# A change to a kernel

A Trainium2 kernel in raw Bass. Each change is traced through the code before it is run; then its result is given, and at the end why.

## The inputs

From the reference program:

~~~python
D_MODEL = 1024
BATCH = 1
SEQ = 512
DEPTH = 2
N_A = DEPTH // 2
N_B = DEPTH - N_A
POOL_WINDOWS = (2, 4, 8, 16)
POOL_GROUPS = len(POOL_WINDOWS)
GROUP_W = D_MODEL // POOL_GROUPS
MLA_HEADS = 8
QK_NOPE = 128
QK_ROPE = 64
V_HEAD = 128
Q_RANK = 768
KV_RANK = 256
ROPE_THETA = 10000.0
ATTN_SCALE = 1.0 / math.sqrt(QK_NOPE + QK_ROPE)
Q_BLOCK = 128
PEER_HEADS = 8
N_KEYS = 128
N_EXPERTS = N_KEYS * N_KEYS
PEER_TOPK = 16
PEER_DQ = 256
PEER_DHALF = PEER_DQ // 2
TOKEN_CHUNK = 128
PLE_DIM = 256
EPS = 1e-6
kernel_name = 'yoco_pool_mla_peer_ple_trunk'
_drawn_inputs = setup_inputs
def setup_inputs(seed: int = 0) -> dict:
    key = jax.random.key(seed)
    ks = jax.random.split(key, 24)
    f32 = jnp.float32
    def nrm(k, shape, fan_in):
        return jax.random.normal(k, shape, f32) * (fan_in ** -0.5)
    def gain(k, shape):
        return 1.0 + 0.02 * jax.random.normal(k, shape, f32)
    D = D_MODEL
    return {
        'x': jax.random.normal(ks[0], (BATCH, SEQ, D), f32),
        'p': jax.random.normal(ks[1], (DEPTH, BATCH, SEQ, PLE_DIM), f32),
        'positions': jax.random.randint(ks[2], (BATCH, 1), 0, 1024, jnp.int32) + jnp.arange(SEQ, dtype=jnp.int32)[None, :],
        'mix_norm': gain(ks[3], (DEPTH, D)),
        'ffn_norm': gain(ks[4], (DEPTH, D)),
        'pool_w': nrm(ks[5], (N_A, POOL_GROUPS, GROUP_W, GROUP_W), GROUP_W),
        'pool_scale': gain(ks[6], (N_A, D)),
        'kv_in_norm': gain(ks[7], (D,)),
        'w_dkv': nrm(ks[8], (D, KV_RANK + QK_ROPE), D),
        'kv_norm': gain(ks[9], (KV_RANK,)),
        'w_ukv': nrm(ks[10], (KV_RANK, MLA_HEADS * (QK_NOPE + V_HEAD)), KV_RANK),
        'w_dq': nrm(ks[11], (N_B, D, Q_RANK), D),
        'q_norm': gain(ks[12], (N_B, Q_RANK)),
        'w_uq': nrm(ks[13], (N_B, Q_RANK, MLA_HEADS * (QK_NOPE + QK_ROPE)), Q_RANK),
        'w_o': nrm(ks[14], (N_B, MLA_HEADS * V_HEAD, D), MLA_HEADS * V_HEAD),
        'peer_wq': nrm(ks[15], (DEPTH, D, PEER_HEADS * PEER_DQ), D),
        'peer_keys': nrm(ks[16], (DEPTH, PEER_HEADS, 2, N_KEYS, PEER_DHALF), PEER_DHALF),
        'peer_u': nrm(ks[17], (DEPTH, N_EXPERTS, D), D),
        'peer_v': nrm(ks[18], (DEPTH, N_EXPERTS, D), PEER_HEADS),
        'ple_norm': gain(ks[19], (DEPTH, D)),
        'ple_wg': nrm(ks[20], (DEPTH, D, D), D),
        'ple_wp': nrm(ks[21], (DEPTH, PLE_DIM, D), PLE_DIM),
        'final_norm': gain(ks[22], (D,)),
    }
def setup_inputs(seed=0):
    import zlib
    import numpy as np
    out = dict(_drawn_inputs(seed))
    spreads = {}
    factors = {'kv_in_norm': 8.0, 'kv_norm': 7.98, 'q_norm': 8.0, 'ple_norm': 7.437, 'final_norm': 2.819}
    for name, (base, spread) in spreads.items():
        noise = np.random.default_rng([zlib.crc32(name.encode()), seed]).standard_normal(out[name].shape)
        drawn = base * np.exp(spread * noise) if base else spread * noise
        out[name] = __import__('jax').numpy.asarray(drawn.astype(out[name].dtype))
    for name, factor in factors.items():
        out[name] = (out[name] * factor).astype(out[name].dtype)
    return out
~~~

## The kernel

This version passes the check below. Parts that the changes do not touch are left out, as marked.

~~~python
import numpy as np
import concourse.bass as bass
from concourse import mybir
from contextlib import ExitStack
F32 = mybir.dt.float32
BF16 = mybir.dt.bfloat16
I32 = mybir.dt.int32
U32 = mybir.dt.uint32
ALU = mybir.AluOpType
ACT = mybir.ActivationFunctionType
AX = mybir.AxisListType.X
P = 128
S, D, DEPTH = 512, 1024, 2
NC = S // P
DB = D // P
PAIRS = DEPTH * NC
WINDOWS = (2, 4, 8, 16)
GW = D // len(WINDOWS)
H, NOPE, ROPE, VH = 8, 128, 64, 128
HEAD_PAIRS = H // 2
HALF = ROPE // 2
QR, KVR = 768, 256
SCALE = 1.0 / float(np.sqrt(NOPE + ROPE))
PH, TOPK = 8, 16
KSEL = PH * TOPK
# ... lines 26 to 30 left out
PIECE = 2048
GROUP = 2
SLOTS = 8
# ... lines 34 to 36 left out
STEP = "step"
# ... lines 38 to 53 left out
C_WIDTH = C_EPS + 1
FULL_ROWS, SHORT = 4, 4
# ... lines 56 to 64 stand in the diff
    return stages_of(["enorm", "gates", "add"], g0, n)
def residual(g):
    return stages_of(["residual"], g, 1)
def ask_first(g0, n):
    return stages_of(["fnorm", "asks0"], g0, n) + rank(g0, 0)
def ask_second(g0, n):
    return stages_of(["asks1"], g0, n)
def keys_values(g0):
    return stages_of(["latent", "keys", "dq", "uq"], g0, 2)
# ... lines 74 to 82 stand in the diff
    residual(2) + attention(4) + ask_first(4, 2),
    residual(3) + ask_second(4, 2) + embed(2, 2) + keys_values(6),
    residual(4) + attention(6) + ask_first(6, 2),
    residual(5) + ask_second(6, 2) + embed(4, 2),
# ... lines 87 to 93 stand in the diff
    rank(4, 1) + rank(5, 0) + rank(5, 1),
    [],
# ... lines 96 to 98 left out
END = residual(7) + embed(7, 1)
SCHEDULE = START + [st for beside, step in zip(BESIDE, STEPS) for st in beside + step] + END
# ... lines 101 to 105 left out
PARTS = {
    "pool": lambda g, n: [3] + [6, 6] * n + [3],
    "fnorm": lambda g, n: [4] + [4] * n + [2],
    "trig": lambda g, n: [6, 0],
    "asks0": lambda g, n: [5 * n] + [6 * n] * 3 + [4 * n] * 2,
# ... lines 111 to 116 stand in the diff
    "add": lambda g, n: [5 * n, 4, 1, 1],
    "latent": lambda g, n: [2, 4, 5, 10, 4, 3, 2],
# ... lines 119 to 124 left out
}
def incs(stage, g0, n):
# ... lines 127 to 135 stand in the diff
        "uq": dict(m_copied=1, b_copied=1),
        "uqp": dict(m_copied=1, b_copied=1, t_filled=n, t_copied=n),
# ... lines 138 to 146 left out
def totals():
    count, at = {}, {}
    for st in SCHEDULE:
        at[st[:2]] = dict(count)
        for name, n in incs(*st).items():
            count[name] = count.get(name, 0) + n
# ... lines 153 to 160 stand in the diff
PIECES = {}
for _stage, _g, _n in SCHEDULE:
# ... lines 163 to 169 left out
def homes():
    found, ringed, first = [], [], {}
    for (name, g0, i), n in PIECES.items():
# ... lines 173 to 179 left out
        else:
            r = len(ringed)
            found.append(("ring", r % RING, r // RING, ringed[r - RING] if r >= RING else None, False))
# ... lines 183 to 197 stand in the diff
        placed[at].append(("beside", st, part))
    return placed
def run_between(stages, gather, close_pair=None):
    running, spread = {}, {"main": None, "beside": None}
    def step(lane):
        if spread[lane]:
            (stage, g0, n), part = spread[lane]
            ended = next(running[stage, g0, n], "ended")
            if ended != STEP:
                assert part < len(PARTS[stage](g0, n)) - 1 or ended == "ended", (stage, part)
                spread[lane] = None
# ... lines 209 to 211 left out
    def begin(lane, st, part):
        finish("main")
        if lane == "beside":
            finish("beside")
        stage, g0, n = st
        if stage in stages:
            if part == 0:
                running[st] = stages[stage](g0, n)
            spread[lane] = st, part
            step(lane)
    def run_all(sts):
        for st in sts:
# ... lines 224 to 230 stand in the diff
            for lane, st, part in parts:
                begin(lane, st, part)
# ... lines 233 to 241 left out
def trunk(nc, consts, pools, gcols, gains, positions, x, pT, uv, weights, keys, out):
    ctx = ExitStack()
    with ctx:
        def sb(name, shape, dt=F32):
            return ctx.enter_context(nc.sbuf_tensor(name, shape, dt))
        def sem(name):
            return ctx.enter_context(nc.semaphore(name))
        W2 = GROUP * P
        X = sb("X", [P, NC, D])
        KV = sb("KV", [P, 2 * NC * D])
# ... lines 252 to 260 stand in the diff
        gc = sb("gc", [P, G_WIDTH])
        gain = sb("gain", [P, D])
        HP = sb("HP", [P, HPB, D])
        A = sb("A", [P, 2, D])
        TT = sb("TT", [P, DB, W2])
        TU = sb("TU", [P, DB, W2])
        SC = sb("SC", [P, PIECE])
        SD = sb("SD", [P, PIECE])
# ... lines 269 to 273 left out
        rstd = sb("rstd", [P, TOTAL["normed"]])
# ... lines 275 to 286 left out
        best = sb("best", [P, PH, TOPK])
        pos_u = sb("pos_u", [P, PH, TOPK], U32)
        half_f = sb("half_f", [P, 2, KSEL])
        shifted = sb("shifted", [P, PH, TOPK])
# ... lines 291 to 293 left out
        nmax = sb("nmax", [P, NC * H])
        asum = sb("asum", [P, NC * H])
# ... lines 296 to 301 stand in the diff
        inv = cst[:, C_INV:C_INV + HALF]
        eps = cst[:, C_EPS:C_EPS + 1]
# ... lines 304 to 306 left out
        M = ps("M", D)
        T = ps("T", D)
# ... lines 309 to 314 stand in the diff
        ckvT = SD[:, 640:640 + 2 * W2].rearrange(blocks, b=2)
        qpe = [SD[:, 512 * i:512 * (i + 1)] for i in range(2)]
        rtmp = SD[:, 1536:2048]
        QT = TU
        QPT = A[0:ROPE, :, :].rearrange("p a (b t) -> p (a b) t", t=W2)
        keysT = TU[:, :, :].rearrange("p k (a t) -> p (k a) t", t=P)
        prob = SC[:, :].rearrange("p (k e s) -> p k e s", k=2, e=2)
        probT = SD[:, 0:D].rearrange("p (e s) -> p e s", e=2)
        adiag = SD[:, D:D + 2 * P].rearrange("p (e t) -> p e t", e=2)
# ... lines 324 to 330 stand in the diff
                    "slot": [sem(f"slot_loaded{i}") for i in range(SLOTS)]}
        keys_loaded = sem("keys_loaded")
        pt_loaded = sem("pt_loaded")
        gain_loaded = sem("gain_loaded")
        weights_used = sem("weights_used")
        normed = sem("normed")
        hat_ready, hp_ready, x_ready = sem("hat_ready"), sem("hp_ready"), sem("x_ready")
        t_filled = sem("t_filled")
        t_copied, m_copied, b_copied = sem("t_copied"), sem("m_copied"), sem("b_copied")
        squared, mixed, pooled = sem("squared"), sem("mixed"), sem("pooled")
# ... lines 341 to 343 left out
        gate_shifted, gate_exped = sem("gate_shifted"), sem("gate_exped")
        idx_ready, gate_ready = sem("idx_ready"), sem("gate_ready")
        rows_loaded = [sem(f"rows_loaded{i}") for i in range(SLOTS)]
        dotted, gelued, weighted, diag_ready = sem("dotted"), sem("gelued"), sem("weighted"), sem("diag_ready")
        pe_added, dve_added = sem("pe_added"), sem("dve_added")
        out_ready, out_stored = sem("out_ready"), sem("out_stored")
        dve_steps = sem("dve_steps")
        trig_shifted, trig_done = sem("trig_shifted"), sem("trig_done")
        copied = (m_copied, b_copied)
        def used(name, g0, i):
# ... lines 354 to 369 stand in the diff
                if name == "ple_wp":
                    width, c = size["add", g0] * P, g0 % NC
                    if groups:
                        sp.wait_ge(weights_used, last_wp)
                    sp.dma_start(pt[:, :, 0:width], pT[g0 // NC, :, :, c * P:c * P + width]).then_inc(pt_loaded, 16)
                    groups, last_wp = groups + 1, n + 1
                where, h, loads, had, there = HOMES[n]
                if where == "ring" and had is not None:
                    sp.wait_ge(weights_used, had + 1)
                if where == "KV" and not there and i == 0:
                    next_ffn = NC + 2 if name == "ple_wg" else g0
                    sp.wait_ge(x_ready, before("x_ready", "fnorm", next_ffn))
                if not there:
# ... lines 383 to 407 stand in the diff
                            pool.wait_ge(weights_used, s - FIRST_SLOT + 1)
                    elif on_dve(n - SLOTS):
                        pool.wait_ge(dve_added, adds_on_dve(n - SLOTS))
                    else:
                        pool.wait_ge(pe_added, adds_on_pe(n - SLOTS))
# ... lines 413 to 417 left out
        def _(pe):
# ... lines 419 to 422 left out
            def transposes(src, n, width=P, at=0):
                for b in range(n):
                    last = nc.tensor.transpose(T[0:width, at + b * P:at + (b + 1) * P],
                                               src[:, b * width:(b + 1) * width], ident)
                return last
# ... lines 428 to 432 left out
            def products(g0, n, name, pieces, lhsT, kb, cols, at=lambda i: i * 256):
                for i in pieces:
                    wp = piece(name, g0, i)
                    for ch in range(n):
                        if ch:
                            yield STEP
                        last = product(MB[ch][:, at(i):at(i) + cols], lhsT, ch, wp, kb, cols)
                    last.then_inc(weights_used, 1)
# ... lines 441 to 444 left out
            def pool_stage(g0, n):
                for i in range(n):
# ... lines 447 to 452 stand in the diff
                        wnd = b // 2
                        dst = T[:, b * P:(b + 1) * P]
# ... lines 455 to 457 left out
                        last = nc.tensor.matmul(dst, hpool[:, g % 2, b * P:(b + 1) * P],
                                                poolm[:, 1 if g else 0, wnd, :], start=(g == 0), stop=True)
                    last.then_inc(t_filled, 1)
                    yield
                    pe.wait_ge(t_copied, before("t_copied", "pool", g0) + i + 1)
                    if i:
                        pe.wait_ge(x_ready, before("x_ready", "pool", g0) + i)
                    else:
                        wait_mb("pool", g0, 1)
# ... lines 467 to 477 stand in the diff
                    pe.wait_ge(t_copied, before("t_copied", "fnorm", g0) + i)
                    transposes(HP[:, (g0 + i) % HPB, :], DB).then_inc(t_filled, 1)
            def asks_stage(half, g0, n):
                stage, width = f"asks{half}", n * P
                def queries(p):
                    dst, name = ((B, "b_copied"), (M, "m_copied"))[p % 2]
# ... lines 484 to 669 left out
            def gather(n):
# ... lines 671 to 674 left out
                if n == mine[0] and g:
                    pe.wait_ge(x_ready, before("x_ready", "residual", g - 1) + 1)
                s = k % SLOTS
                pe.wait_ge(diag_ready, adds_on_pe(n))
                for half in range(2):
                    last = nc.tensor.matmul(acc[:, half * 512:half * 512 + 512],
                                            diag[adds_on_pe(n) % DIAGS][:],
                                            slot[s][:, D + half * 512:D + half * 512 + 512],
# ... lines 683 to 689 stand in the diff
            def norm(stage, g0, src, width, i=0):
# ... lines 691 to 694 left out
                nc.scalar.activation(rms[:, n:n + 1], ss[:, n:n + 1], ACT.Sqrt, bias=eps, scale=1.0 / width
# ... lines 696 to 715 stand in the diff
                    nc.scalar.activation(TT[:, :, i * P:(i + 1) * P], T[:, :].rearrange(blocks, t=P), ACT.Copy
                                         ).then_inc(t_copied, 1)
            def asks_stage(half, g0, n):
                stage = f"asks{half}"
                for p in range(4):
                    yield
                    act.wait_ge(weights_used, used("wq", g0, 4 * half + p))
                    if p >= 2:
                        act.wait_ge(t_filled, before("t_filled", stage, g0) + p - 1)
                    nc.scalar.activation(asked[:, p % 2, :, 0:n * P],
                                         (B, M)[p % 2][:, :].rearrange("p (e t) -> p e t", e=2)[:, :, 0:n * P],
                                         ACT.Copy).then_inc((b_copied, m_copied)[p % 2], 1)
            def trig_stage(g, n):
# ... lines 729 to 740 stand in the diff
                    norm("latent", g0, X[:, (g0 + i) % NC, :], D, i)
# ... lines 742 to 820 left out
            def add_stage(g0, n):
                yield
                yield
                if g0 >= NC:
                    for i in range(n):
                        act.wait_ge(x_ready, before("x_ready", "add", g0) + i + 1)
                        norm("add", g0, X[:, (g0 + i) % NC, :], D, i)
                    yield
                    for i in range(n):
                        c = (g0 + i) % NC
                        act.wait_ge(out_ready, c + 1)
# ... lines 832 to 845 stand in the diff
                nc.scalar.activation(w[:, s:s + 1], act_a[:, s:s + 1], ACT.Copy, scale=gate[:, g % HPB, k:k + 1]
                                     ).then_inc(weighted, 1)
                if not on_dve(n):
                    act.wait_ge(weighted, n + 1)
# ... lines 850 to 855 stand in the diff
        @block.vector
        def _(dve):
            steps = [0]
            def step(ins):
                ins.then_inc(dve_steps, 1)
                steps[0] += 1
            def settle():
                dve.wait_ge(dve_steps, steps[0])
            def reciprocal_rms(stage, g0, i=0):
                n = norm_number(stage, g0, i)
                dve.wait_ge(normed, n + 1)
# ... lines 867 to 869 left out
            def columns(at, n):
                return gc[:, at:at + n].unsqueeze(2).broadcast_to([P, n, P])
            def pool_stage(g0, n):
                def mix(i):
                    g = g0 + i
# ... lines 875 to 890 stand in the diff
                mix(0)
                for i in range(n):
                    yield
# ... lines 894 to 910 stand in the diff
                step(nc.vector.max(tops[:, 0:8], values))
                settle()
                step(nc.vector.match_replace(left, tops[:, 0:8], values, LOW))
                step(nc.vector.max_index(places[:, 0:8], tops[:, 0:8], values))
                settle()
                step(nc.vector.max(tops[:, 8:16], left))
                settle()
                return nc.vector.max_index(places[:, 8:16], tops[:, 8:16], left)
            def asks_stage(half, g0, n):
                stage = f"asks{half}"
                yield
                for p in range(4):
                    yield
                    dve.wait_ge(t_filled, before("t_filled", stage, g0) + p + 1)
                    j = p % 2
                    for r in range(2 * n):
# ... lines 927 to 929 left out
                        if r < 2 * n - 1:
# ... lines 931 to 941 stand in the diff
                    place[:, :].unsqueeze(1).broadcast_to([P, 2 * nh, TOPK]), ALU.bitwise_or))
                cand = SC[:, 0:nh * CANDS].rearrange("p (h c) -> p h c", h=nh)
                left = SC[:, D:D + nh * CANDS].rearrange("p (h c) -> p h c", h=nh)
                for rows, cols, at in ((slice(0, FULL_ROWS), TOPK, slice(0, FULL)),
                                       (slice(FULL_ROWS, TOPK), SHORT, slice(FULL, CANDS))):
                    count = rows.stop - rows.start
                    step(nc.vector.tensor_tensor(
                        cand[:, :, at].rearrange("p h (i j) -> p h i j", j=cols),
                        top[:, i, hs, 0, rows].unsqueeze(3).broadcast_to([P, nh, count, cols]),
# ... lines 951 to 995 stand in the diff
                step(nc.vector.reduce_sum(gsum[:, hs], shifted[:, hs, :], axis=AX))
# ... lines 997 to 999 left out
                nc.vector.tensor_tensor(gate[:, g % HPB, ks].rearrange("p (h k) -> p h k", h=nh), shifted[:, hs, :],
# ... lines 1001 to 1006 stand in the diff
                magic = float(np.float32(1.5 * 2 ** 23))
# ... lines 1008 to 1166 left out
            def add_stage(g0, n):
                yield
                dve.wait_ge(weights_used, used("ple_wp", g0, 0))
                for i in range(n):
                    name = ("m_copied", "b_copied")[i]
                    dve.wait_ge(copied[i], before(name, "add", g0))
                    nc.vector.tensor_tensor(A[:, i, :], A[:, i, :], MB[i][:, :], ALU.mult).then_inc(copied[i], 1)
                    yield STEP
                for i in range(n):
                    c, name = (g0 + i) % NC, ("m_copied", "b_copied")[i]
                    dve.wait_ge(copied[i], before(name, "add", g0) + 1)
                    nc.vector.tensor_tensor(X[:, c, :], X[:, c, :], A[:, i, :], ALU.add).then_inc(x_ready, 1)
                    if i < n - 1:
                        yield STEP
                if g0 >= NC:
# ... lines 1182 to 1188 stand in the diff
                        nc.vector.scalar_tensor_tensor(outs[c], X[:, c, :], r, gain[:, :], ALU.mult, ALU.mult
# ... lines 1190 to 1196 stand in the diff
            def add_late():
                while late:
# ... lines 1199 to 1203 left out
                    nc.vector.scalar_tensor_tensor(Xc, slot[s][:, D:2 * D], w[:, s:s + 1], Xc,
                                                   ALU.mult, ALU.add).then_inc(dve_added, 1)
            def gather(n):
# ... lines 1207 to 1209 left out
                nc.vector.tensor_tensor_reduce(
                    out=slot[s][:, 0:D], in0=slot[s][:, 0:D], in1=HP[:, g % HPB, :], scale=1.0, scalar=0.0,
                    op0=ALU.mult, op1=ALU.add, accum_out=a[:, s:s + 1]).then_inc(dotted, 1)
# ... lines 1213 to 1215 left out
            def close_pair(g):
                add_late()
# ... lines 1218 to 1224 stand in the diff
    c = np.zeros((P, C_WIDTH), np.float32)
    c[:, C_IDENT:C_IDENT + P] = np.eye(P)
# ... lines 1227 to 1230 left out
    pools = np.zeros((P, 3, len(WINDOWS), P), np.float32)
# ... lines 1232 to 1243 left out
def kernel(x, p, positions, mix_norm, ffn_norm, pool_w, pool_scale, kv_in_norm, w_dkv, kv_norm, w_ukv,
# ... lines 1245 to 1248 left out
     w_o, peer_wq, peer_keys, peer_u, peer_v, ple_norm, ple_wg, ple_wp, final_norm) = (
        np.asarray(v) for v in (
            x, p, positions, mix_norm, ffn_norm, pool_w, pool_scale, kv_in_norm, w_dkv, kv_norm, w_ukv, w_dq, q_norm,
            w_uq, w_o, peer_wq, peer_keys, peer_u, peer_v, ple_norm, ple_wg, ple_wp, final_norm))
    consts, pools = shape_constants()
    arrays = {
# ... lines 1255 to 1262 stand in the diff
    }
    for l in range(DEPTH):
# ... lines 1265 to 1296 left out
~~~

## The check

Each version is built for the chip and then run in the instruction-level simulator with its race detector on. The run must end, and the outputs must be finite and agree with the reference within bounds. A version can fail by a data race, a semaphore race, a deadlock, NaN or inf, wrong values, a read of memory that it has not written, or a refusal by the build. The simulator fills memory that was never written with NaN and refuses most reads of bytes that still belong to an earlier tile.

## Change 1, to the kernel above

~~~diff
--- before.py
+++ after.py
@@ -56,9 +56,15 @@
 FULL = FULL_ROWS * TOPK
 CANDS = FULL + (TOPK - FULL_ROWS) * SHORT
 G_KV, G_MIX1, G_PLE, G_CKV, G_Q = 0, DB, 2 * DB, 4 * DB, 4 * DB + KVR // P
-G_WIDTH = G_Q + QR // P
+G_MIX0 = G_Q + QR // P
+G_FFN0 = G_MIX0 + DB
+G_WIDTH = G_FFN0 + DB
 def stages_of(names, g0, n):
     return [(name, g0, n) for name in names]
+RANKS = {"rank0": (0, 4), "rank1": (4, 4), "rank_a": (0, 1), "rank_b": (1, 1), "rank_c": (2, 2)}
+def ranks_of(g):
+    names = ("rank_a", "rank_b", "rank_c", "rank1") if g == 0 else ("rank0", "rank1")
+    return {RANKS[name][0] * TOPK: name for name in names}
 def rank(g, half):
     return stages_of([f"rank{half}"], g, 1)
 def embed(g0, n):
@@ -74,9 +80,9 @@
 def attention(g0):
     return (stages_of(["uqp"], g0, 2) + stages_of(["heads"], g0, 1) + stages_of(["heads"], g0 + 1, 1) +
             stages_of(["wo"], g0, 2))
-START = stages_of(["pool"], 0, 1) + ask_first(0, 1)
+START = stages_of(["pool", "fnorm", "asks0", "rank_a"], 0, 1)
 STEPS = [
-    (ask_second(0, 1) + stages_of(["pool"], 1, 1) + stages_of(["pool"], 2, 2) + ask_first(1, 1) +
+    (ask_second(0, 1) + stages_of(["pool"], 1, 3) + ask_first(1, 1) +
      stages_of(["trig"], 0, 1)),
     residual(0) + ask_second(1, 1) + ask_first(2, 2),
     residual(1) + ask_second(2, 2) + embed(0, 2) + keys_values(4),
@@ -87,7 +93,7 @@
     residual(6) + embed(6, 1),
 ]
 BESIDE = [
-    rank(0, 1),
+    stages_of(["rank_b", "rank_c"], 0, 1) + rank(0, 1),
     rank(1, 1),
     rank(2, 1) + rank(3, 0) + rank(3, 1),
     [],
@@ -111,6 +117,9 @@
     "asks1": lambda g, n: [5 * n] + [6 * n] * 3 + [3 * n] * 2,
     "rank0": lambda g, n: [10, 10],
     "rank1": lambda g, n: [10, 10],
+    "rank_a": lambda g, n: [3, 3],
+    "rank_b": lambda g, n: [3, 3],
+    "rank_c": lambda g, n: [5, 5],
     "residual": lambda g, n: [2, 0],
     "enorm": lambda g, n: [4] + [4] * n + [2],
     "gates": lambda g, n: [5 * n] * 4 + [2],
@@ -127,9 +136,8 @@
     second = 1 if n == 2 else 0
     return {
         "pool": dict(normed=n, t_filled=n, t_copied=n, x_ready=n, pooled=n - 1),
-        "fnorm": dict(normed=n, hp_ready=n, t_filled=n, t_copied=n),
-        "rank0": dict(idx_ready=1),
-        "rank1": dict(idx_ready=1),
+        "fnorm": dict(normed=n, hp_ready=n, t_filled=n if g0 else 2, t_copied=n if g0 else 2),
+        **{name: dict(idx_ready=1) for name in RANKS},
         "latent": dict(normed=2 * n, hat_ready=n, t_filled=n + 1, t_copied=n + 1, m_copied=1, b_copied=1),
         "keys": dict(m_copied=2, b_copied=2),
         "dq": dict(normed=n, m_copied=1, b_copied=1, t_filled=n, t_copied=n),
@@ -153,8 +161,8 @@
     return at, count
 AT, TOTAL = totals()
 EMBED_GROUPS = [g0 for s, g0, n in SCHEDULE if s == "enorm"]
-KEY_GROUPS = [g0 for i, (s, g0, n) in enumerate(SCHEDULE) if s == "asks0" and any(
-    t in ("pool", "latent") for t, _, _ in SCHEDULE[max([0] + [j for j in range(i) if SCHEDULE[j][0] == "asks0"]):i])]
+KEY_GROUPS = [g0 for i, (s, g0, n) in enumerate(SCHEDULE) if s == "asks0" and (g0 == 0 or any(
+    t == "latent" for t, _, _ in SCHEDULE[max([0] + [j for j in range(i) if SCHEDULE[j][0] == "asks0"]):i]))]
 PLACE = {g0 + i: i for s, g0, n in SCHEDULE if s == "fnorm" for i in range(n)}
 def before(name, stage, g0):
     return AT[stage, g0].get(name, 0)
@@ -183,15 +191,24 @@
             ringed.append(n)
     return found
 HOMES = homes()
+STARTED = 3
+START_PARTS = [(st, part) for st in START
+               for part in range(STARTED if st[0] == "asks0" else len(PARTS[st[0]](*st[1:])))]
+LATER = [(0, "main", "asks0", 3), (2, "beside", "rank_b", 0), (3, "beside", "rank_b", 1), (5, "main", "asks0", 4),
+         (8, "main", "asks0", 5), (10, "beside", "rank_c", 0), (13, "beside", "rank_c", 1)]
 def placed_parts(g):
     placed, done = [[] for _ in range(KSEL)], 0
     begin, last = DVE_HEAD - 1, KSEL - 18
+    if g == 0:
+        begin = LATER[-1][0]
+        for at, lane, name, part in LATER:
+            placed[at].append((lane, (name, 0, 1), part))
     total = max(PACE * last, sum(sum(PARTS[st[0]](*st[1:])) for st in STEPS[g]))
     for st in STEPS[g]:
         for part, share in enumerate(PARTS[st[0]](*st[1:])):
             placed[begin + int(done * (last - begin) / total)].append(("main", st, part))
             done += share
-    beside = [(st, part) for st in BESIDE[g] for part in range(len(PARTS[st[0]](*st[1:])))]
+    beside = [(st, part) for st in BESIDE[g] if st[0] not in ("rank_b", "rank_c") for part in range(len(PARTS[st[0]](*st[1:])))]
     for i, (st, part) in enumerate(beside):
         first = 2 + max(u for u in range(KSEL) if any(s[0] == "asks1" for _, s, _ in placed[u]))
         at = first + 8 * i if i < 2 else first + 18 + (i - 2) * (last - 10 - first - 18) // 3
@@ -224,7 +241,8 @@
             for part in range(len(PARTS[st[0]](*st[1:]))):
                 begin("main", st, part)
         finish("main")
-    run_all(START)
+    for st, part in START_PARTS:
+        begin("main", st, part)
     for g in range(PAIRS):
         for k, parts in enumerate(placed_parts(g)):
             began = [lane for lane, _, _ in parts]
@@ -252,9 +270,8 @@
         KT = KV[:, 0:NC * D].rearrange("p (h s) -> p h s", h=H)
         V = KV[:, NC * D:2 * NC * D].rearrange("p (c d) -> p c d", c=NC)
         poolm = KV[:, 0:12 * P].rearrange("p (k w t) -> p k w t", k=3, w=4)
-        mix_gain = KV[:, 12 * P:12 * P + D]
-        pool_scale = KV[:, 12 * P + D:12 * P + 2 * D]
-        hpool = KV[:, 12 * P + 2 * D:12 * P + 4 * D].rearrange("p (i d) -> p i d", i=2)
+        pool_scale = KV[:, 12 * P:12 * P + D]
+        hpool = KV[:, 12 * P + D:12 * P + 3 * D].rearrange("p (i d) -> p i d", i=2)
         KPE = sb("KPE", [ROPE, S])
         cs = sb("cs", [P, 2, NC, HALF])
         cst = sb("cst", [P, C_WIDTH])
@@ -296,6 +313,7 @@
         arec = sb("arec", [P, NC * H])
         pos_i = sb("pos_i", [P, NC], I32)
         pos_f = sb("pos_f", [P, NC])
+        rooted = sb("rooted", [P, 1])
         ident = cst[:, C_IDENT:C_IDENT + P]
         mask = cst[:, C_MASK:C_MASK + P]
         iota = cst[:, C_IOTA:C_IOTA + TOPK]
@@ -309,6 +327,7 @@
         B = ps("B", D)
         MB = (M, B)
         blocks = "p (b t) -> p b t"
+        TP = TT[:, :, P:2 * P]
         asked = A[:, :, :].rearrange("p a (q t) -> p a q t", q=4)[:, :, 0:2, :]
         ckv = [SD[:, 320 * i:320 * i + KVR] for i in range(2)]
         kpe = [SD[:, 320 * i + KVR:320 * (i + 1)] for i in range(2)]
@@ -324,7 +343,10 @@
         wanted = half_f[:, :, KSEL // 2:KSEL].bitcast(U32)
         apart = SC[:, :].bitcast(U32)
         outs = [TU[:, 4 * i:4 * i + 4, :].rearrange("p b t -> p (b t)") for i in range(2)] + [SD[:, 0:D], SD[:, D:2 * D]]
-        cst_loaded, const_loaded, late_loaded = sem("cst_loaded"), sem("const_loaded"), sem("late_loaded")
+        cst_loaded, cols_loaded, scale_loaded = sem("cst_loaded"), sem("cols_loaded"), sem("scale_loaded")
+        pools_loaded, positions_loaded, one_ready = sem("pools_loaded"), sem("positions_loaded"), sem("one_ready")
+        later_pools_loaded = sem("later_pools_loaded")
+        half_pooled, half_ready = sem("half_pooled"), sem("half_ready")
         x_loaded = [sem(f"x_loaded{c}") for c in range(NC)]
         w_loaded = {"ring": [sem(f"ring_loaded{i}") for i in range(RING)],
                     "KV": [sem(f"kept_loaded{i}") for i in range(4)],
@@ -354,16 +376,13 @@
             return PIECES[name, g0, i] + 1
         def norm_number(stage, g0, i=0):
             return before("normed", stage, g0) + i
-        CONSTS, LATE = 2, 4
         block = ctx.enter_context(nc.Block())
         @block.sync
         def _(sp):
             sp.dma_start(X[:, 0, :], x[0:P, :]).then_inc(x_loaded[0], 16)
             sp.dma_start(cst[:], consts).then_inc(cst_loaded, 16)
-            sp.dma_start(mix_gain, gains[0:1, :].broadcast_to([P, D])).then_inc(const_loaded, 16)
-            sp.dma_start(KV[:, 0:12 * P], pools).then_inc(const_loaded, 16)
-            late_constants = ((pool_scale, gains[1:2, :].broadcast_to([P, D])), (gain[:], gains[2:3, :].broadcast_to([P, D])),
-                              (gc[:], gcols), (pos_i[:], positions))
+            sp.dma_start(KV[:, 0:4 * P], pools[:, 0:4 * P]).then_inc(pools_loaded, 16)
+            sp.dma_start(gc[:], gcols).then_inc(cols_loaded, 16)
             groups = 0
             for (name, g0, i), n in PIECES.items():
                 size = {st[:2]: st[2] for st in SCHEDULE}
@@ -383,25 +402,29 @@
                     src = weights[name, g0 // NC][i]
                     sp.dma_start(places[where][h][:, 0:src.shape[1]], src).then_inc(w_loaded[where][h], 16)
                 if n == 0:
-                    for dst, values in late_constants:
-                        sp.dma_start(dst, values).then_inc(late_loaded, 16)
-                if name == "wq" and i == 1 and g0 in KEY_GROUPS:
-                    sp.wait_ge(x_ready, before("x_ready", "fnorm", g0))
+                    sp.dma_start(pool_scale, gains[0:1, :].broadcast_to([P, D])).then_inc(scale_loaded, 16)
+                if name == "wq" and i == (1 if g0 else 0) and g0 in KEY_GROUPS:
+                    if g0:
+                        sp.wait_ge(x_ready, before("x_ready", "fnorm", g0))
                     sp.dma_start(TU[:, :, :], keys[g0 // NC]).then_inc(keys_loaded, 16)
+                    if g0 == 0:
+                        sp.dma_start(gain[:], gains[1:2, :].broadcast_to([P, D])).then_inc(gain_loaded, 16)
                 if n == FIRST_PIECES - 1:
+                    sp.dma_start(KV[:, 4 * P:12 * P], pools[:, 4 * P:12 * P]).then_inc(later_pools_loaded, 16)
+                    sp.dma_start(pos_i[:], positions).then_inc(positions_loaded, 16)
                     for c in range(1, NC):
                         sp.dma_start(X[:, c, :], x[c * P:(c + 1) * P, :]).then_inc(x_loaded[c], 16)
                 if (name, i) == ("wq", 7) and g0 in (NC - 2, PAIRS - 2):
                     sp.wait_ge(hp_ready, g0 + 2)
-                    sp.dma_start(gain[:], gains[3 + g0 // NC:4 + g0 // NC, :].broadcast_to([P, D])
+                    sp.dma_start(gain[:], gains[2 + g0 // NC:3 + g0 // NC, :].broadcast_to([P, D])
                                  ).then_inc(gain_loaded, 16)
         @block.gpsimd
         def _(pool):
+            nc.gpsimd.memset(rooted[:], 1.0).then_inc(one_ready, 1)
             for g in range(PAIRS):
                 for k in range(KSEL):
-                    if k % (KSEL // 2) == 0:
-                        half = k // (KSEL // 2)
-                        pool.wait_ge(idx_ready, before("idx_ready", f"rank{half}", g) + 1)
+                    if k in ranks_of(g):
+                        pool.wait_ge(idx_ready, before("idx_ready", ranks_of(g)[k], g) + 1)
                     n, s = g * KSEL + k, k % SLOTS
                     if n < SLOTS:
                         if s >= FIRST_SLOT:
@@ -447,6 +470,7 @@
                     yield
                     g = g0 + i
                     pe.wait_ge(mixed, g + 1)
+                    pe.wait_ge(later_pools_loaded if g else pools_loaded, 16)
                     if g:
                         pe.wait_ge(t_copied, before("t_copied", "pool", g0) + i)
                     for b in range(DB):
@@ -467,11 +491,20 @@
                         wp = piece("pool_w", g0, 0)
                     for wnd in range(len(WINDOWS)):
                         for k in range(2):
-                            last = nc.tensor.matmul(M[:, wnd * GW:(wnd + 1) * GW], TU[:, 2 * wnd + k, 0:P],
+                            last = nc.tensor.matmul(M[:, wnd * GW:(wnd + 1) * GW], TP[:, 2 * wnd + k, :],
                                                     wp[:, (2 * wnd + k) * GW:(2 * wnd + k + 1) * GW],
                                                     start=(k == 0), stop=(k == 1))
+                        if g == 0 and wnd == 1:
+                            last.then_inc(half_pooled, 1)
                     last.then_inc(pooled if i < n - 1 else weights_used, 1)
             def fnorm_stage(g0, n):
+                if g0 == 0:
+                    yield
+                    pe.wait_ge(t_copied, before("t_copied", "fnorm", 0))
+                    for half in range(2):
+                        pe.wait_ge((half_ready, x_ready)[half], 1)
+                        transposes(X[:, 0, half * 512:half * 512 + 512], 4, at=half * 512).then_inc(t_filled, 1)
+                    return
                 for i in range(n):
                     yield
                     pe.wait_ge(hp_ready, g0 + i + 1)
@@ -683,7 +716,6 @@
                                             start=(n == mine[0]), stop=(n == mine[-1]))
                 last.then_inc(pe_added, 1)
             pe.wait_ge(cst_loaded, 16)
-            pe.wait_ge(const_loaded, 16 * CONSTS)
             run_between(stages, gather)
         @block.scalar
         def _(act):
@@ -696,20 +728,18 @@
                                      ).then_inc(normed, 1)
             def pool_stage(g0, n):
                 for i in range(n):
+                    if i:
+                        yield STEP
                     act.wait_ge(x_loaded[g0 + i], 16)
                     norm("pool", g0, X[:, g0 + i, :], D, i)
-                for i in range(n):
-                    yield
-                    yield
-                    act.wait_ge(t_filled, before("t_filled", "pool", g0) + i + 1)
-                    if i:
-                        act.wait_ge(pooled, before("pooled", "pool", g0) + i)
-                    nc.scalar.activation(TU[:, :, 0:P], T[:, :].rearrange(blocks, t=P), ACT.Copy).then_inc(t_copied, 1)
+                yield
             def fnorm_stage(g0, n):
                 act.wait_ge(x_ready, before("x_ready", "fnorm", g0))
                 for i in range(n):
                     norm("fnorm", g0, X[:, (g0 + i) % NC, :], D, i)
                 yield
+                if g0 == 0:
+                    return
                 for i in range(n):
                     yield
                     act.wait_ge(t_filled, before("t_filled", "fnorm", g0) + i + 1)
@@ -729,12 +759,18 @@
                 yield
                 act.wait_ge(trig_shifted, 1)
                 nc.scalar.activation(cs[:, :, :, :], cs[:, :, :, :], ACT.Sin).then_inc(trig_done, 1)
-            def rank_stage(half, g, n):
-                yield
-                turn = before("idx_ready", f"rank{half}", g) + 1
-                act.wait_ge(gate_shifted, turn)
-                hs = slice(4 * half, 4 * half + 4)
-                nc.scalar.activation(shifted[:, hs, :], shifted[:, hs, :], ACT.Exp).then_inc(gate_exped, 1)
+            def rank_stage(name, g, n):
+                yield
+                h0, nh = RANKS[name]
+                act.wait_ge(gate_shifted, before("idx_ready", name, g) + 1)
+                hs = slice(h0, h0 + nh)
+                if g == 0:
+                    r = norm_number("fnorm", 0)
+                    act.wait_ge(hp_ready, 1)
+                    nc.scalar.activation(shifted[:, hs, :], shifted[:, hs, :], ACT.Exp, scale=rstd[:, r:r + 1]
+                                         ).then_inc(gate_exped, 1)
+                else:
+                    nc.scalar.activation(shifted[:, hs, :], shifted[:, hs, :], ACT.Exp).then_inc(gate_exped, 1)
             def latent_stage(g0, n):
                 act.wait_ge(x_ready, before("x_ready", "latent", g0))
                 for i in range(n):
@@ -832,14 +868,16 @@
                         act.dma_start(out[c * P:(c + 1) * P, :], outs[c]).then_inc(out_stored, 16)
             stages = dict(pool=pool_stage, fnorm=fnorm_stage, asks0=lambda g, n: asks_stage(0, g, n),
                           asks1=lambda g, n: asks_stage(1, g, n), trig=trig_stage,
-                          rank0=lambda g, n: rank_stage(0, g, n), rank1=lambda g, n: rank_stage(1, g, n),
+                          rank0=lambda g, n: rank_stage("rank0", g, n), rank1=lambda g, n: rank_stage("rank1", g, n),
+                          rank_a=lambda g, n: rank_stage("rank_a", g, n), rank_b=lambda g, n: rank_stage("rank_b", g, n),
+                          rank_c=lambda g, n: rank_stage("rank_c", g, n),
                           latent=latent_stage, keys=keys_stage, dq=dq_stage, uq=uq_stage, uqp=uqp_stage,
                           heads=heads_stage, enorm=enorm_stage, gates=gates_stage, add=add_stage)
             def gather(n):
                 g, k = divmod(n, KSEL)
-                s, half = k % SLOTS, k // (KSEL // 2)
-                if k % (KSEL // 2) == 0:
-                    act.wait_ge(gate_ready, before("idx_ready", f"rank{half}", g) + 1)
+                s = k % SLOTS
+                if k in ranks_of(g):
+                    act.wait_ge(gate_ready, before("idx_ready", ranks_of(g)[k], g) + 1)
                 act.wait_ge(dotted, n + 1)
                 nc.scalar.activation(act_a[:, s:s + 1], a[:, s:s + 1], ACT.Gelu_apprx_tanh).then_inc(gelued, 1)
                 act.wait_ge(gelued, n + 1)
@@ -850,6 +888,8 @@
                     if adds_on_pe(n) > DIAGS:
                         act.wait_ge(pe_added, adds_on_pe(n) - DIAGS)
                     nc.scalar.activation(diag[adds_on_pe(n) % DIAGS][:], ident, ACT.Copy, scale=w[:, s:s + 1]).then_inc(diag_ready, 1)
+            act.wait_ge(one_ready, 1)
+            nc.scalar.activation(rooted[:], rooted[:], ACT.Sqrt)
             act.wait_ge(cst_loaded, 16)
             run_between(stages, gather)
             act.wait_ge(out_stored, 16 * NC)
@@ -875,16 +915,33 @@
                     r = reciprocal_rms("pool", g0, i)
                     if g >= 2:
                         dve.wait_ge(t_filled, before("t_filled", "pool", g0) + i)
-                    nc.vector.scalar_tensor_tensor(hpool[:, g % 2, :], X[:, g, :], r, mix_gain, ALU.mult, ALU.mult
-                                                   ).then_inc(mixed, 1)
-                def add(i):
-                    g = g0 + i
-                    if g == 0:
-                        dve.wait_ge(late_loaded, 16 * LATE)
+                    nc.vector.tensor_scalar(hpool[:, g % 2, :], X[:, g, :], r, None, ALU.mult).then_inc(mixed, 1)
+                def turned(i):
+                    if g0 + i == 0:
+                        dve.wait_ge(cols_loaded, 16)
+                    dve.wait_ge(t_filled, before("t_filled", "pool", g0) + i + 1)
+                    nc.vector.tensor_tensor(TP, T[:, :].rearrange(blocks, t=P), columns(G_MIX0, DB), ALU.mult
+                                            ).then_inc(t_copied, 1)
+                def product_done(i):
                     if i < n - 1:
                         dve.wait_ge(pooled, before("pooled", "pool", g0) + i + 1)
                     else:
                         dve.wait_ge(weights_used, used("pool_w", g0, 0))
+                def add_first():
+                    dve.wait_ge(scale_loaded, 16)
+                    for half in range(2):
+                        at = slice(half * 512, half * 512 + 512)
+                        if half:
+                            product_done(0)
+                        else:
+                            dve.wait_ge(half_pooled, 1)
+                        step(nc.vector.tensor_tensor(SD[:, at], M[:, at], pool_scale[:, at], ALU.mult))
+                        settle()
+                        nc.vector.tensor_tensor(X[:, 0, at], X[:, 0, at], SD[:, at], ALU.add
+                                                ).then_inc((half_ready, x_ready)[half], 1)
+                def add(i):
+                    g = g0 + i
+                    product_done(i)
                     step(nc.vector.tensor_tensor(SD[:, 0:D], M[:, :], pool_scale, ALU.mult))
                     settle()
                     nc.vector.tensor_tensor(X[:, g, :], X[:, g, :], SD[:, 0:D], ALU.add).then_inc(x_ready, 1)
@@ -894,17 +951,28 @@
                     if i:
                         add(i - 1)
                     yield
+                    turned(i)
                     if i < n - 1:
                         mix(i + 1)
                 yield
-                add(n - 1)
+                if g0:
+                    add(n - 1)
+                else:
+                    add_first()
             def fnorm_stage(g0, n):
                 yield
+                if g0 == 0:
+                    for half in range(2):
+                        dve.wait_ge(t_filled, before("t_filled", "fnorm", 0) + half + 1)
+                        nc.vector.tensor_tensor(TT[:, 4 * half:4 * half + 4, 0:P],
+                                                T[:, half * 512:half * 512 + 512].rearrange(blocks, t=P),
+                                                columns(G_FFN0 + 4 * half, 4), ALU.mult).then_inc(t_copied, 1)
+                    dve.wait_ge(gain_loaded, 16)
                 for i in range(n):
                     g = g0 + i
                     r = reciprocal_rms("fnorm", g0, i)
                     if g == NC:
-                        dve.wait_ge(gain_loaded, 16)
+                        dve.wait_ge(gain_loaded, 32)
                     nc.vector.scalar_tensor_tensor(HP[:, g % HPB, :], X[:, g % NC, :], r, gain[:, :], ALU.mult, ALU.mult
                                                    ).then_inc(hp_ready, 1)
             def top16(values, left, tops, places):
@@ -931,11 +999,12 @@
                             step(found)
                             yield STEP
                     found.then_inc(t_copied, 1)
-            def rank_stage(half, g, n):
-                i, hs, nh = PLACE[g], slice(4 * half, 4 * half + 4), 4
-                asks = f"asks{half}", g - i
-                turn = before("idx_ready", f"rank{half}", g) + 1
-                dve.wait_ge(t_copied, before("t_copied", *asks) + 4)
+            def rank_stage(name, g, n):
+                h0, nh = RANKS[name]
+                i, hs, nk = PLACE[g], slice(h0, h0 + nh), nh * TOPK
+                asks = f"asks{h0 // 4}", g - i
+                turn = before("idx_ready", name, g) + 1
+                dve.wait_ge(t_copied, before("t_copied", *asks) + h0 % 4 + nh)
                 step(nc.vector.tensor_tensor(
                     keyed[:, hs, :, :].rearrange("p h e j -> p (h e) j"),
                     top_u[:, i, hs, :, :].rearrange("p h e j -> p (h e) j"),
@@ -951,45 +1020,48 @@
                         top[:, i, hs, 1, 0:cols].unsqueeze(2).broadcast_to([P, nh, count, cols]), ALU.add))
                 settle()
                 for h in range(nh):
-                    yield STEP
+                    if nh > 1:
+                        yield STEP
                     settle()
-                    step(top16(cand[:, h, :], left[:, h, :], best[:, 4 * half + h, :], pos_u[:, 4 * half + h, :]))
+                    step(top16(cand[:, h, :], left[:, h, :], best[:, h0 + h, :], pos_u[:, h0 + h, :]))
                 settle()
                 nc.vector.tensor_tensor(shifted[:, hs, :], best[:, hs, :], best[:, hs, 0:1].broadcast_to([P, nh, TOPK]),
                                         ALU.subtract).then_inc(gate_shifted, 1)
                 yield
-                nk = nh * TOPK
                 flat = pos_u[:, hs, :].rearrange("p h k -> p (h k)")
-                step(nc.vector.tensor_scalar(wanted[:, 0, :], flat, 2, None, ALU.logical_shift_right))
-                settle()
-                step(nc.vector.tensor_scalar(half_f[:, 0, 0:nk], wanted[:, 0, :], float(FULL // 4), 0.0,
+                step(nc.vector.tensor_scalar(wanted[:, 0, 0:nk], flat, 2, None, ALU.logical_shift_right))
+                settle()
+                step(nc.vector.tensor_scalar(half_f[:, 0, 0:nk], wanted[:, 0, 0:nk], float(FULL // 4), 0.0,
                                              ALU.subtract, ALU.max))
                 settle()
                 step(nc.vector.scalar_tensor_tensor(flat, half_f[:, 0, 0:nk], float(TOPK - SHORT), flat,
                                                     ALU.mult, ALU.add))
                 settle()
-                step(nc.vector.tensor_scalar(wanted[:, 0, :], flat, TOPK * (TOPK - 1), 3, ALU.bitwise_and,
+                step(nc.vector.tensor_scalar(wanted[:, 0, 0:nk], flat, TOPK * (TOPK - 1), 3, ALU.bitwise_and,
                                              ALU.logical_shift_left))
-                step(nc.vector.tensor_scalar(wanted[:, 1, :], flat, TOPK - 1, 7, ALU.bitwise_and,
+                step(nc.vector.tensor_scalar(wanted[:, 1, 0:nk], flat, TOPK - 1, 7, ALU.bitwise_and,
                                              ALU.logical_shift_left))
                 settle()
                 for p in range(2):
-                    yield STEP
-                    v = apart[:, p * D:(p + 1) * D]
+                    if nh > 1 or p:
+                        yield STEP
+                    v = apart[:, p * D:p * D + nk * TOPK]
                     step(nc.vector.tensor_tensor(
                         v.rearrange("p (h k j) -> p h k j", h=nh, k=TOPK),
                         keyed[:, hs, p, :].unsqueeze(2).broadcast_to([P, nh, TOPK, TOPK]),
-                        wanted[:, p, :].rearrange("p (h k) -> p h k", h=nh).unsqueeze(3)
+                        wanted[:, p, 0:nk].rearrange("p (h k) -> p h k", h=nh).unsqueeze(3)
                         .broadcast_to([P, nh, TOPK, TOPK]), ALU.bitwise_xor))
-                    yield STEP
+                    if nh > 1:
+                        yield STEP
                     settle()
                     q = p
                     step(nc.vector.tensor_reduce(half_f[:, q, 0:nk],
-                                                 apart[:, q * D:(q + 1) * D].rearrange("p (n j) -> p n j", j=TOPK),
+                                                 apart[:, q * D:q * D + nk * TOPK].rearrange("p (n j) -> p n j", j=TOPK),
                                                  AX, ALU.min))
-                yield STEP
-                settle()
-                ks = slice(half * nk, (half + 1) * nk)
+                if nh > 1:
+                    yield STEP
+                settle()
+                ks = slice(h0 * TOPK, h0 * TOPK + nk)
                 nc.vector.scalar_tensor_tensor(idx[:, g % HPB, ks], half_f[:, 0, 0:nk], float(P), half_f[:, 1, 0:nk],
                                                ALU.mult, ALU.add).then_inc(idx_ready, 1)
                 dve.wait_ge(gate_exped, turn)
@@ -1001,6 +1073,7 @@
                                         grec[:, hs].unsqueeze(2).broadcast_to([P, nh, TOPK]), ALU.mult
                                         ).then_inc(gate_ready, 1)
             def trig_stage(g, n):
+                dve.wait_ge(positions_loaded, 16)
                 step(nc.vector.tensor_copy(pos_f[:], pos_i[:]))
                 settle()
                 angle, turns = SC[:, 0:NC * HALF], SC[:, 512:512 + NC * HALF]
@@ -1182,7 +1255,7 @@
                     yield
                     yield
                     if g0 == NC:
-                        dve.wait_ge(gain_loaded, 32)
+                        dve.wait_ge(gain_loaded, 48)
                     for i in range(n):
                         c = (g0 + i) % NC
                         r = reciprocal_rms("add", g0, i)
@@ -1190,7 +1263,9 @@
                                                        ).then_inc(out_ready, 1)
             stages = dict(pool=pool_stage, fnorm=fnorm_stage, asks0=lambda g, n: asks_stage(0, g, n),
                           asks1=lambda g, n: asks_stage(1, g, n), trig=trig_stage,
-                          rank0=lambda g, n: rank_stage(0, g, n), rank1=lambda g, n: rank_stage(1, g, n),
+                          rank0=lambda g, n: rank_stage("rank0", g, n), rank1=lambda g, n: rank_stage("rank1", g, n),
+                          rank_a=lambda g, n: rank_stage("rank_a", g, n), rank_b=lambda g, n: rank_stage("rank_b", g, n),
+                          rank_c=lambda g, n: rank_stage("rank_c", g, n),
                           latent=latent_stage, dq=dq_stage, uqp=uqp_stage, heads=heads_stage, wo=wo_stage,
                           residual=residual_stage, enorm=enorm_stage, add=add_stage)
             late = []
@@ -1218,7 +1293,6 @@
             dve.wait_ge(cst_loaded, 16)
             step(nc.vector.tensor_scalar(place[:], iota, float(P), None, ALU.mult))
             settle()
-            dve.wait_ge(const_loaded, 16 * CONSTS)
             run_between(stages, gather, close_pair)
 def shape_constants():
     t = np.arange(P)
@@ -1255,8 +1329,8 @@
         "consts": consts,
         "pools": pools,
         "gcols": np.concatenate([v.reshape(-1, P).T for v in (kv_in_norm, mix_norm[1], ple_norm[0], ple_norm[1],
-                                                              kv_norm, q_norm[0])], axis=1),
-        "gains": np.stack([mix_norm[0], pool_scale[0], ffn_norm[0], ffn_norm[1], final_norm]),
+                                                              kv_norm, q_norm[0], mix_norm[0], ffn_norm[0])], axis=1),
+        "gains": np.stack([pool_scale[0], ffn_norm[0], ffn_norm[1], final_norm]),
         "positions": positions.reshape(NC, P).T,
         "x": x.reshape(S, D),
         "pT": p.reshape(DEPTH, S, PLE // P, P).transpose(0, 3, 2, 1),
~~~

### Trace

1. The hunks, in order.
- Constants: `G_MIX0`, `G_FFN0`, `RANKS`, `ranks_of`. Chunk 0 rank splits into rank_a, rank_b, rank_c and rank1.
- Schedule: `pool` 1,3 as one stage; PARTS and increments; chunk 0 fnorm counts 2 in t_filled and t_copied.
- `KEY_GROUPS` loses the pool condition; `START_PARTS` and `LATER` spread asks0.
- KV layout: `mix_gain` gone, pool_scale and hpool moved. New `rooted`, and `TP = TT[:, :, P:2*P]`.
- New semaphores; SP loads reordered; `gains` has four rows, indexed 1, then 2 and 3.
- GpSimd memset of `rooted`, and `ranks_of` waits.
- PE: pools waits, TP, half_pooled, chunk 0 fnorm from X.
- ACT: the pool copy goes, Exp gets a scale, a Sqrt warm-up is added.
- DVE: `turned`, `add_first`, fnorm for chunk 0, rank sizes.

2. Column constants. G_MIX0 = 32+2+6 = 40, G_FFN0 = 48, width 56. The gcols list gives 8+8+8+8+2+6+8+8 = 56, mix_norm[0] at 40 and ffn_norm[0] at 48. They agree. KV ends at 12*128+3*1024 = 4608 of 8192.

3. Does moving the mix gain behind the pooling change values? Pooling is a matmul over time on `hpool`, linear per channel. `turned` multiplies transposed block b by `gc[:, 40+b]`, the gain of that partition's channel. The factor commutes, so the product is the same.

4. Loads before first reads. gc: DVE waits `cols_loaded` 16 in `turned` at chunk 0. pool_scale: `scale_loaded` 16 in `add_first`, with later adds on the same engine. poolm: chunk 0 uses plane 0, inside `KV[:, 0:4*P]`, under pools_loaded; chunks 1 to 3 wait `later_pools_loaded`. pos_i: `positions_loaded` in trig. gain: waits 16, 32, 48 match rows 1, 2, 3, and the reloads follow `hp_ready` 4 and 8. Each name has its writer.

5. PE and DVE at chunk 0. `half_pooled` fires after wnd 1, so M[0:512] (one bank) is complete; PE then writes the other bank while DVE reads the first. No shared bank. DVE writes X[0:512], raises half_ready, then X[512:1024], raises x_ready. PE waits half_ready, transposes four blocks into T's first bank; waits x_ready 1, fills the second. DVE waits t_filled 1+1 and 1+2, one bank each, and raises t_copied twice. The table says 2 and 2, so later counts hold.

6. Does ACT, waiting only on x_ready, see the first half of X? The first add precedes the second on one Vector queue, and a step with `settle` stands between. The Trainium skill's PSUM page says ScalarE and VectorE queues are strict FIFO, and its VectorE page says a following op starts after the pipe empties, but warns that this is not a visibility fence for same-engine reads. Here the reader waits on a later instruction's completion, with a further settled step after the first add. DVE's own reread follows t_filled, which PE raised after both semaphores. Closed.

7. TP hazards in `pool` 1,3. Parts are 2*3+2 = 8. DVE part 2i+1 runs `add(i-1)`, part 2i+2 runs `turned(i)`; PE transposes in 2i+1 and multiplies in 2i+2. `turned(1)` rewrites TP after `add(0)` waited pooled 1, so the matmul reading TP ended. The last, `turned(2)`, follows pooled 2. PE product 1 waits x_ready before rewriting M. mix for g=2 (i=1) overwrites hpool[0] after t_filled +1, when chunk 1 has read chunk 0's rows. mix for g=3 waits +2. Ordered.

8. Is TP disturbed by asks? The input of chunk 0's queries lives in TT[:, :, 0:P]. Good.

9. Keys. TU is no longer written by pool, so chunks 1 and 2 can keep the keys loaded with wq piece 0. latent stands before asks0(4) and asks0(6), so KEY_GROUPS = [0, 4, 6]. The line by which PE waits keys_loaded is left out; an index into KEY_GROUPS is consistent. The first load needs no wait, since nothing used TU before.

10. Normalisation. Chunk 0 scores come from unnormalised X times gain. Top-16 of each half and of the sums is invariant under a positive factor per token. Softmax gets `scale=rstd[:, r:r+1]` with r = 1, the fnorm number, after hp_ready 1, which DVE raises after using that rstd. rank1 at g=0 takes the same branch. HP is still normalised by DVE. Values agree.

11. Split ranks. asks0 on DVE: part 2 is p=0, part 3 p=1, part 4 p=2, part 5 p=3. START runs parts 0 to 2; rank_a waits t_copied +1. k=0 runs part 3, and rank_b at k=2 waits +2 after `finish("main")`. Parts 4, 5 run at k=5, 8; rank_c at k=10 waits +4. All increments precede on DVE. idx_ready turns are 1, 2, 3, 4 and gathers at k = 0, 16, 32, 64 ask for those.

12. Can rank_c interleave with asks1? rank_c part 1 begins at k=13 with five STEP yields, ending near k=18. asks1's first DVE body is part 2, share 11; with total at least 118 it falls near k=22, or somewhat earlier if PACE (left out) enlarges the total: at 140, k=20. rank_b part 1 at k=3 has one STEP, finished by k=4. No overlap appears.

13. Rank shapes. nk = 16, 32, 64; wanted is 64 wide, `apart` regions at most 1024, cand at most 448. Writes and reduces use the same slices. The idx slice is `h0*16`, so rank_b gives 16:32, rank_c 32:64, rank1 64:128.

14. Deadlock over early slots? Slot s waits `weights_used` s-FIRST_SLOT+1. FIRST_SLOT is left out. If five pieces start in slots (pool_w, wq0..3), slot 7 needs wq3. ACT's part 4 waits wq3's use, which suggests PE has it by part 4, at k=5, before gather 7. At k=5 PE needs only gathers 0 to 4, whose dots DVE issued. A larger piece count would reach wq4 in asks1 at k=13 and hang, but no printed line says so. DVE's rank_b gate wait at k=3 is met by ACT at k=3, behind dots 0 to 2.

15. Operands: `tensor_scalar` with a [P,1] scalar; PSUM T as the only PSUM input; GpSimd memset on SBUF. `rooted` is written, then ACT waits one_ready. All legal.

16. No certain fault was found. The riskiest access is the TP half of TT shared with fnorm and asks, closed by `dve.wait_ge(t_filled, ...)` and the pooled wait in `product_done`. The remaining doubt is the hidden FIRST_SLOT count against the delayed asks0 parts, a possible hang. The forecast is a pass.

Verdict before the run: it passes the check (chance of passing: 77 in 100).

### Result

The version passed the check.

## Why change 1 passed

A near version failed with a semaphore race:

~~~text
SemaphoreRace: PE (I-4365) waits for semaphore $103 pools_loaded >= 16, which can be met by SP (I-54) (incremented it to 16) and also by SP (I-64) (incremented it to 32): on hardware the wait may pass after either.
~~~

From that version to this one:

~~~diff
--- before.py
+++ after.py
@@ -346,4 +346,5 @@
         cst_loaded, cols_loaded, scale_loaded = sem("cst_loaded"), sem("cols_loaded"), sem("scale_loaded")
         pools_loaded, positions_loaded, one_ready = sem("pools_loaded"), sem("positions_loaded"), sem("one_ready")
+        later_pools_loaded = sem("later_pools_loaded")
         half_pooled, half_ready = sem("half_pooled"), sem("half_ready")
         x_loaded = [sem(f"x_loaded{c}") for c in range(NC)]
@@ -410,5 +411,5 @@
                         sp.dma_start(gain[:], gains[1:2, :].broadcast_to([P, D])).then_inc(gain_loaded, 16)
                 if n == FIRST_PIECES - 1:
-                    sp.dma_start(KV[:, 4 * P:12 * P], pools[:, 4 * P:12 * P]).then_inc(pools_loaded, 16)
+                    sp.dma_start(KV[:, 4 * P:12 * P], pools[:, 4 * P:12 * P]).then_inc(later_pools_loaded, 16)
                     sp.dma_start(pos_i[:], positions).then_inc(positions_loaded, 16)
                     for c in range(1, NC):
@@ -470,5 +471,5 @@
                     g = g0 + i
                     pe.wait_ge(mixed, g + 1)
-                    pe.wait_ge(pools_loaded, 32 if g else 16)
+                    pe.wait_ge(later_pools_loaded if g else pools_loaded, 16)
                     if g:
                         pe.wait_ge(t_copied, before("t_copied", "pool", g0) + i)
~~~

The easiest place to break is the split load of `pools`. SP issues `pools[:, 0:4 * P]` early and `pools[:, 4 * P:12 * P]` after the first pieces, and no printed SP wait makes the second DMA follow PE's wait for the first or the first's own increments. In the near version both raised `pools_loaded`, and PE at chunk 0 waited for 16. The message says that wait can be met by SP (I-54), which takes the semaphore to 16, and also by SP (I-64), which takes it to 32. PE could then pass before plane 0 of `poolm` has landed.

The deciding rule is in the message and in the Trainium skill's DMA page: completion is not FIFO per issuing engine, and with two DMAs in flight on one semaphore the later one's early engine increments can fill the count. That page advises one semaphore per in-flight slot.

`pe.wait_ge(later_pools_loaded if g else pools_loaded, 16)` keeps it right, since each semaphore now has one DMA and its full count of 16.

`gain_loaded` still takes three DMAs with waits at 16, 32 and 48. It is safe because `sp.wait_ge(hp_ready, g0 + 2)` precedes each reload, and DVE raises `hp_ready` only after its earlier gain wait. Whether the near version reads stale bytes on a chip was not run.

The trace in hindsight. The forecast was right. Step 4 decided it, but only in part: "Each name has its writer" matches names to loads and never asks whether two DMAs in flight can meet one wait, which is what separates the near version. It did give the order of the gain reloads, `hp_ready` 4 and 8, correctly.

Step 12 miscounts: its 118 leaves out the 20 of rank0 for chunk 1, which `ask_first(1, 1)` adds. The printed shares of `STEPS[0]` sum to 138, so part 2 of asks1 falls at k=20 or earlier, not near k=22. Step 16 called TP the riskiest access, while the near failure lay in the pools semaphore. Step 9 relied on an unprinted `keys_loaded` wait, step 12 on a guessed PACE, step 14 on a guessed FIRST_SLOT. Step 14's gate wait "at k=3" stands after a `yield STEP`; step 12 has it done by k=4, and the stepping lines are left out. The pass settles the doubt about a hang in the simulator.

To carry over. When one constant load is split into several DMAs, check that every wait on their semaphore can be met by one set of increments only: a semaphore for each DMA, or waits only for the total of all of them, or an issue of the next that waits for the full count of the previous one or for its consumer.
